# A change to a kernel

A Trainium2 kernel in Tile. Each change is traced through the code before it is run; then its result is given, and at the end why.

## The inputs

From the reference program:

~~~python
D_MODEL = 2048
BATCH = 1
SEQ = 256
DEPTH = 1
N_BRANCH = 4
BRANCH_WIDTH = D_MODEL // 4
LRU_WIDTH = BRANCH_WIDTH
LRU_BLOCKS = 8
LRU_BLOCK_DIM = LRU_WIDTH // LRU_BLOCKS
LRU_CONV = 4
LRU_C = 8.0
POOL_WIDTH = BRANCH_WIDTH
POOL_WINDOWS = (2, 4, 8, 16)
POOL_GROUPS = 4
POOL_GROUP_DIM = POOL_WIDTH // POOL_GROUPS
SCONV_WIDTH = BRANCH_WIDTH
SCONV_K = 3
ATTN_HEADS = 8
HEAD_DIM = BRANCH_WIDTH // ATTN_HEADS
ATTN_WIDTH = ATTN_HEADS * HEAD_DIM
Q_BLOCK = 128
D_FF = 4 * D_MODEL
EPS = 1e-6
IN_SIZES = (LRU_WIDTH, POOL_WIDTH, 3 * SCONV_WIDTH, 3 * ATTN_WIDTH, ATTN_HEADS, N_BRANCH * D_MODEL)
N_IN = sum(IN_SIZES)
HEAD_DIM_2 = 128
DIL_GROUPS = ((128, 1), (512, 4), (2048, 16))
HEADS_PER_DIL_GROUP = 4
N_HEADS_A = HEADS_PER_DIL_GROUP * len(DIL_GROUPS)
N_HEADS_B = 4
WIDTH_A = N_HEADS_A * HEAD_DIM_2
WIDTH_B = N_HEADS_B * HEAD_DIM_2
A_OUT = HEADS_PER_DIL_GROUP * HEAD_DIM_2
D_IN = 3 * WIDTH_A + 3 * WIDTH_B + 2 * D_MODEL
D_FF_2 = 5632
CONV_WIDTH = 3
def setup_inputs(seed=0):
    out = dict(first_inputs(seed))
    for name, value in second_inputs(seed + 1).items():
        if name != "x":
            out[name + "_2"] = value
    return out
def setup_inputs(seed=0):
    import zlib
    import numpy as np
    out = dict(_drawn_inputs(seed))
    spreads = {}
    factors = {'lru_br': 40.266, 'lru_bi': 28.859, 'q_norm_g': 4.137, 'k_norm_g': 4.253, 'conv_b_2': 8.0}
    for name, (base, spread) in spreads.items():
        noise = np.random.default_rng([zlib.crc32(name.encode()), seed]).standard_normal(out[name].shape)
        drawn = base * np.exp(spread * noise) if base else spread * noise
        out[name] = __import__('jax').numpy.asarray(drawn.astype(out[name].dtype))
    for name, factor in factors.items():
        out[name] = (out[name] * factor).astype(out[name].dtype)
    return out
~~~

## The kernel

This version passes the check below. Parts that the changes do not touch are left out, as marked.

~~~python
import math
from contextlib import ExitStack
import numpy as np
import concourse.bass as bass
import concourse.tile as tile
from concourse import mybir
from concourse._compat import with_exitstack
F32 = mybir.dt.float32
F32R = mybir.dt.float32r
AF = mybir.ActivationFunctionType
ALU = mybir.AluOpType
P = 128
SEQ = 256
# ... lines 14 to 18 left out
FF2 = 5632
C1 = [8] * 8
C2 = [8, 8, 8, 8, 6, 6]
# ... lines 22 to 29 stand in the diff
    a = w.reshape(k // (gk * P), gk, P, n // (nb * P), nb * P)
    return np.ascontiguousarray(a.transpose(3, 0, 2, 1, 4)).reshape(-1, P, gk * nb * P)
def _chunk_units(w, chunks):
# ... lines 33 to 39 left out
VEC = {}
def _vec_layout():
    o = 0
    for name, n in (
        ("norm_mix_g", 16), ("norm_mlp_g", 16), ("lru_w", 16), ("lru_b", 4), ("lru_br", 4),
        ("lru_bi", 4), ("lru_lam", 4), ("pool_scale", 4), ("sconv_w", 12), ("q_g", 1), ("k_g", 1),
        ("forget_b", 1), ("g_mix_pre_2", 16), ("g_mix_post_2", 16), ("g_ffn_pre_2", 16),
        ("g_ffn_post_2", 16), ("conv_w_2", 264), ("conv_b_2", 88),
# ... lines 48 to 51 left out
NVEC = _vec_layout()
def _pack(inp):
# ... lines 54 to 79 left out
    wr, wi = i["lru_wr"][0], i["lru_wi"][0]
# ... lines 81 to 91 left out
    def head(m, h):
# ... lines 93 to 112 left out
    vec = np.zeros((P, NVEC), np.float32)
# ... lines 114 to 137 left out
def _consts():
# ... lines 139 to 166 left out
    for g, (win, dil) in enumerate(((128, 1), (512, 4), (2048, 16))):
# ... lines 168 to 175 left out
    m[:, 256:384] = (r[None, :] > r[:, None])
    m[:, 384:512] = -(r[:, None] > r[None, :]).astype(np.float32)
    m[:, 512:640] = -1.0
# ... lines 179 to 192 stand in the diff
        pool = lambda name, **kw: ctx.enter_context(tc.tile_pool(name=name, **kw))
        self.cp = pool("cp", bufs=1)
        self.wp = pool("wp", bufs=1)
# ... lines 196 to 202 stand in the diff
        return self.gp.tile(list(shape), dt, name=f"g{self.n}", tag="g", bufs=NGRAN)
    def tmp(self, shape=(P, 2, SEQ), dt=F32, tag="t", bufs=3):
        self.n += 1
        return self.tp.tile(list(shape), dt, name=f"t{self.n}", tag=tag, bufs=bufs)
    def small(self, n=2):
        self.n += 1
        return self.tp.tile([P, n], F32, name=f"s{self.n}", tag="s", bufs=24)
    def ps(self):
        self.n += 1
        return self.pp.tile([P, 512], F32, name=f"m{self.n}", tag="m", bufs=4)
    def load(self, src):
        t = self.gran(src.shape)
        self.nc.sync.dma_start(t, src)
        return t
# ... lines 217 to 304 stand in the diff
            x = g.hl[kt]
            first, last = kt == 0, kt == g.nkt - 1
            if g.kind == "as":
                for t in range(2):
                    xh, xl = x[:, t * P:(t + 1) * P], x[:, SEQ + t * P:SEQ + (t + 1) * P]
                    o = g.ps[:, t, :]
                    nc.tensor.matmul(o, xh, hi[:, j * w:(j + 1) * w], start=first, stop=False)
                    nc.tensor.matmul(o, xh, lo[:, j * w:(j + 1) * w], start=False, stop=False)
                    nc.tensor.matmul(o, xl, hi[:, j * w:(j + 1) * w], start=False, stop=last)
                continue
            for b in range(g.nb):
                o = g.ps[:, b, :]
                h = hi[:, j * w + b * P:j * w + (b + 1) * P]
                l = lo[:, j * w + b * P:j * w + (b + 1) * P]
                if g.kind == "fold":
                    o = o[:, 0:SEQ]
                    nc.tensor.matmul(o, h, x[:, 0:SEQ], start=first, stop=False)
                    nc.tensor.matmul(o, h, x[:, SEQ:], start=False, stop=False)
                    nc.tensor.matmul(o, l, x[:, 0:SEQ], start=False, stop=last)
# ... lines 324 to 342 stand in the diff
            nc.scalar.copy(hl[:, 0:SEQ], src)
            nc.vector.tensor_tensor(hl[:, SEQ:], src, hl[:, 0:SEQ], op=ALU.subtract)
# ... lines 345 to 371 stand in the diff
        acc = st["acc"]
        ps = self.ps()
        for t in range(2):
            for h in range(2):
                nc.tensor.matmul(ps[:, 2 * t:2 * t + 2], acc[:, h, t * P:(t + 1) * P], self.ones[:, 0:2],
# ... lines 377 to 382 left out
        st["tok"] = y
        yield
        b = self.gran((P, 2, P))
# ... lines 386 to 390 left out
        row = self.gran()
        nc.scalar.copy(row[:, 0], ps2[:, 0:SEQ])
        nc.scalar.copy(row[:, 1], ps2[:, 0:SEQ])
        st["row"] = row
# ... lines 395 to 401 left out
    def prologue(self, dma):
        nc, a = self.nc, self.a
        self.vecs = self.cp.tile([P, NVEC], F32, name="vecs")
        nc.sync.dma_start(self.vecs, a["vec"])
        x = [self.gran() for _ in range(8)]
        ax = a["x"].rearrange("p (t n s) -> p t n s", n=2, s=SEQ)
        def loadx(q):
            for t in range(2 * q, 2 * q + 2):
                nc.sync.dma_start(x[t], ax[:, t])
        loadx(0)
        dma()
        base = self.cp.tile([P, a["c_base"].shape[1]], F32, name="base")
        nc.sync.dma_start(base, a["c_base"])
        loadx(1)
        loadx(2)
        dma()
        loadx(3)
        self.ident = base[:, 0:P]
        self.ones = base[:, P:2 * P]
        self.inv = base[:, 2 * P:2 * P + 16]
        self.selw = base[:, 2 * P + 16:2 * P + 160]
        self.hmask = base[:, 2 * P + 160:2 * P + 168]
        self.st1 = {}
        def prep():
            for t in range(8):
                for j in range(2):
# ... lines 428 to 444 stand in the diff
        self.xn1 = xn = []
        st = None
        self.x = [None] * 8
        qk, f, v, xs = [], [], [], []
        self.y = [[None] * 4 for _ in range(4)]
        done = {"n": 0}
        def side(gen):
            def wrapped():
                yield from gen
                done["n"] += 1
            self.side.append(wrapped())
# ... lines 456 to 464 stand in the diff
                        side(fn())
            return evac
        def evac_f(ps):
# ... lines 468 to 481 stand in the diff
            return [[(ap[g * per + j], nk) for j in range(per)] for g in range(ap.shape[0] // per)]
        lru = lambda: self.lru(xs)
# ... lines 484 to 495 stand in the diff
        self.merged = merged = []
        macc = {}
# ... lines 498 to 510 stand in the diff
                else:
                    nc.vector.tensor_tensor(g, ps[:, :, 0:SEQ], g, op=ALU.mult)
                    nc.vector.tensor_tensor(macc[j], macc[j], g, op=ALU.add)
                if k == 0 and j >= 6:
                    ax = a["x"].rearrange("p (t n s) -> p t n s", n=2, s=SEQ)
# ... lines 516 to 526 stand in the diff
        AHEAD = 2
        for j in range(8 + AHEAD):
            for k in range(4):
                if j < 8:
                    G.append(Group("ws", 2, gu[4 * j + k], xn, evac_gate(j, k)))
                jb = j - AHEAD
                if jb >= 0:
                    need = (lambda: done["n"] == NSIDE) if jb == 0 else None
                    G.append(Group("fold", 2, bu[4 * jb + k], self.y[k], evac_branch(jb, k), need))
        del G[-1:-1]
        self.st2 = {}
# ... lines 538 to 549 stand in the diff
        for t, u in enumerate(us(a["w_out"], 2, 8)):
            G.append(Group("ws", 2, u, merged, evac_out(t)))
        hid = [[] for _ in C1]
        self.st3 = {}
# ... lines 554 to 579 stand in the diff
        up = us(a["w_up"], 2, 8)
        downs, o = [], 0
        for c, n in enumerate(C1):
            row = []
            for t in range(8):
                e = P * n * 256
                row.append([(a["w_down"][o:o + e].rearrange("(p e) -> p e", p=P), n)])
                o += e
            downs.append(row)
        ui = 0
        for c in range(len(C1) + 1):
            if c < len(C1):
                for _ in range(C1[c] // 2):
                    G.append(Group("ws", 2, up[ui], u1, evac_up(c)))
                    ui += 1
            if c > 0:
                for t in range(8):
                    G.append(Group("ws", 2, downs[c - 1][t], hid[c - 1], evac_down(c - 1, t)))
        return G
    def lru(self, xs):
        nc = self.nc
        w2 = self.wlru
        lam, _ = VEC["lru_lam"][0], 0
# ... lines 603 to 606 left out
        nc.scalar.activation(e, e, AF.Exp, scale=-1.0)
        nc.scalar.activation(e, e, AF.Ln, bias=1.0)
# ... lines 609 to 613 left out
        us = []
        for i in range(2):
            x = xs[i]
            u = self.gran()
            for j in range(2):
                t = 2 * i + j
                nc.vector.tensor_scalar(u[:, j], x[:, j], self.vec("lru_w", 12 + t), self.vec("lru_b", t),
                                        op0=ALU.mult, op1=ALU.add)
                for k in range(1, 4):
                    nc.vector.scalar_tensor_tensor(u[:, j, k:], x[:, j, :SEQ - k], self.vec("lru_w", (3 - k) * 4 + t),
                                                   u[:, j, k:], op0=ALU.mult, op1=ALU.add)
                yield
            us.append(u)
        rs, gs = [], []
        for i in range(2):
            pr, pi = self.ps(), self.ps()
            for j in range(2):
                t = 2 * i + j
                nc.tensor.matmul(pr[:, j * SEQ:(j + 1) * SEQ], w2[0][:, t * P:(t + 1) * P], us[i][:, j], start=True, stop=True)
                nc.tensor.matmul(pi[:, j * SEQ:(j + 1) * SEQ], w2[1][:, t * P:(t + 1) * P], us[i][:, j], start=True, stop=True)
            yield
            r, g = self.gran(), self.gran()
            for j in range(2):
                t = 2 * i + j
                nc.scalar.activation(r[:, j], pr[:, j * SEQ:(j + 1) * SEQ], AF.Sigmoid, bias=self.vec("lru_br", t))
                nc.scalar.activation(g[:, j], pi[:, j * SEQ:(j + 1) * SEQ], AF.Sigmoid, bias=self.vec("lru_bi", t))
            nc.vector.tensor_tensor(us[i], us[i], g, op=ALU.mult)
# ... lines 641 to 643 left out
        for i in range(2):
            for j in range(2):
                t = 2 * i + j
                nc.scalar.activation(gs[i][:, j], rs[i][:, j], AF.Tanh, scale=c8[:, t:t + 1])
                nc.scalar.activation(rs[i][:, j], rs[i][:, j], AF.Exp, scale=c8[:, t:t + 1])
            yield
# ... lines 650 to 656 stand in the diff
                yield
        for i in range(2):
            nc.scalar.activation(gs[i], gs[i], AF.Sqrt)
        yield
# ... lines 661 to 667 stand in the diff
        xs[0] = xs[1] = None
    def emit_y(self, k, t, src, scale=None):
        hl = self.hl_tile()
        self.split_act(hl, src, scale)
        self.y[k][t] = hl
    def pool(self, xs, half):
        nc = self.nc
        x = xs[2 + half]
        for j in range(2):
            g = 2 * half + j
            src = x[:, j]
            s = None
            for d in range(g + 1):
                k = 1 << d
                n = self.gran((P, SEQ))
                nc.vector.tensor_tensor(n[:, k:], src[:, k:], src[:, :SEQ - k], op=ALU.add)
                nc.vector.tensor_copy(n[:, 0:k], src[:, 0:k])
                src = n
# ... lines 686 to 692 stand in the diff
            nc.vector.tensor_tensor(pl[:, 0:win - 1], e[:, 0:win - 1], x[:, j, 0:win - 1], op=ALU.subtract)
            yield
            ps = self.ps()
            nc.tensor.matmul(ps[:, 0:SEQ], self.wpool[:, g * P:(g + 1) * P], pl, start=True, stop=True)
            yield
            self.emit_y(1, g, ps[:, 0:SEQ], self.vec("pool_scale", g))
            yield
        xs[2 + half] = None
    def sconv(self, xs, half):
        nc = self.nc
        a, b, c = xs[4 + 3 * half], xs[5 + 3 * half], xs[6 + 3 * half]
        flat = [a[:, 0], a[:, 1], b[:, 0], b[:, 1], c[:, 0], c[:, 1]]
# ... lines 705 to 711 stand in the diff
            yield
            for k in (1, 2):
                nc.vector.scalar_tensor_tensor(o[:, k:], v[:, :SEQ - k], self.vec("sconv_w", (2 - k) * 4 + t),
# ... lines 715 to 721 left out
    def attn1(self, qk, f, v):
# ... lines 723 to 727 left out
        nc.vector.tensor_scalar(z, z, self.vec("forget_b"), None, op0=ALU.add)
        nc.scalar.activation(sc, z, AF.Abs)
        nc.scalar.activation(sc, sc, AF.Exp, scale=-1.0)
# ... lines 731 to 737 stand in the diff
        yield
        L, X = lx[:, 0], lx[:, 1]
        nc.vector.tensor_copy(L[0:8], sc[0:8])
# ... lines 741 to 744 left out
        ps = self.ps()
        for t in range(4):
            sq = self.tmp()
            nc.scalar.activation(sq, qk[t], AF.Square)
# ... lines 749 to 753 left out
        vv, r = self.gran(), self.gran()
# ... lines 755 to 760 left out
        nc.vector.tensor_scalar(q8, self.vec("q_g"), 0.125, None, op0=ALU.mult)
        yield
        for t in range(4):
# ... lines 764 to 769 left out
            g = q8 if t < 2 else self.vec("k_g")
            nc.vector.scalar_tensor_tensor(qk[t].rearrange("p n s -> p (n s)"), qk[t].rearrange("p n s -> p (n s)"), g,
                                           ps, op0=ALU.mult, op1=ALU.mult)
            yield
        for t in range(4):
            q, k = qk[t // 2][:, t % 2], qk[2 + t // 2][:, t % 2]
# ... lines 776 to 803 left out
            for hh in range(2):
                pt = yield from self.transp(es[hh])
# ... lines 806 to 812 left out
    def softmax(self, S, mask, scale):
# ... lines 814 to 816 left out
        for i, (lo, hi) in enumerate(((0, P), (P, 384))):
            nc.vector.tensor_tensor_reduce(out=e[:, lo:hi], in0=S[:, lo:hi], in1=mask[:, lo:hi], scale=scale,
# ... lines 819 to 822 left out
        for i, (lo, hi) in enumerate(((0, P), (P, 384))):
            nc.scalar.activation(e[:, lo:hi], e[:, lo:hi], AF.Exp, bias=ng[:, i:i + 1], accum_out=sm[:, i:i + 1])
        return e, sm
    def rowscale(self, e, r):
        for i, (lo, hi) in enumerate(((0, P), (P, 384))):
            self.nc.vector.tensor_scalar(e[:, lo:hi], e[:, lo:hi], r[:, i:i + 1], None, op0=ALU.mult)
    def transp(self, e):
        nc = self.nc
        ps = self.ps()
# ... lines 832 to 834 left out
        pt = self.gran((P, 384))
        nc.vector.tensor_copy(pt, ps[:, 0:384])
        yield
        return pt
    def pv(self, y, v, pt, first, last):
        nc = self.nc
        nc.tensor.matmul(y[:, 0:SEQ], v[:, 0], pt[:, 0:SEQ], start=first, stop=False)
        nc.tensor.matmul(y[:, P:SEQ], v[:, 1], pt[:, SEQ:384], start=False, stop=last)
    def block2(self):
        nc, a = self.nc, self.a
        G = []
        xn, st = self.xn2, self.st3
# ... lines 847 to 849 left out
        def side(gen):
            def wrapped():
                yield from gen
                done["n"] += 1
            self.side.append(wrapped())
        def us(ap, per, nk):
# ... lines 856 to 862 stand in the diff
                o = self.gran((P, 512))
                nc.scalar.activation(o, ps[:, t], AF.Copy, scale=st["tok"][:, t:t + 1])
                v.append(o)
# ... lines 866 to 874 stand in the diff
                    cur.clear()
                    return
                s = (i - 4) // 3
                if len(cur) == 1:
                    bms[s] = [self.load(a["c_bm"][4 * g + s]) for g in range(3)]
                if len(cur) == 3:
                    side(self.dil(s, list(cur), v, bms.pop(s)))
                    cur.clear()
            return evac
        vu = us(a["w2_v"], 4, 4)
        qu = us(a["w2_qk"], 2, 8)
        G.append(Group("as", 4, vu[0], xn, evac_v))
        for i in range(4):
            G.append(Group("ws", 2, qu[i], xn, evac_qk(i)))
        for i in range(1, 4):
            G.append(Group("as", 4, vu[i], xn, evac_v))
        for i in range(4, 16):
            G.append(Group("ws", 2, qu[i], xn, evac_qk(i)))
        gate, macc = {}, {}
        merged = []
# ... lines 895 to 907 stand in the diff
                else:
# ... lines 909 to 918 stand in the diff
        for j in range(8 + AHEAD):
            for k in range(2):
                if j < 8:
                    G.append(Group("ws", 2, gu[2 * j + k], xn, evac_gate(j, k)))
                jb = j - AHEAD
                if jb >= 0:
                    need = (lambda: done["n"] == 8) if jb == 0 else None
                    G.append(Group("fold", 2, bu[2 * jb + k], self.y2[k], evac_branch(jb, k), need))
        mix = [None] * 8
        st4, st5, st6 = {}, {}, {}
        u2, ph = [], []
        e = [None] * 8
        def post(src, sta, gname, then):
            yield from self.rstd(sta)
            for t in range(8):
                row = sta["row"]
                nc.vector.tensor_tensor(src[t], src[t], row, op=ALU.mult)
# ... lines 936 to 962 stand in the diff
        for t, u in enumerate(us(a["w2_out"], 2, 8)):
            G.append(Group("ws", 2, u, merged, evac_out(t)))
        pt = []
# ... lines 966 to 978 stand in the diff
        hid = [[] for _ in C2]
# ... lines 980 to 1013 stand in the diff
        def evac_down(c, t):
# ... lines 1015 to 1025 stand in the diff
        up = us(a["w2_up"], 2, 8)
        downs, o = [], 0
        for c, n in enumerate(C2):
            row = []
            for t in range(8):
                el = P * n * 256
                row.append([(a["w2_down"][o:o + el].rearrange("(p e) -> p e", p=P), n)])
                o += el
            downs.append(row)
        ui = 0
        for c in range(len(C2) + 1):
            if c < len(C2):
                for _ in range(C2[c]):
                    G.append(Group("ws", 2, up[ui], u2, evac_up(c, ui)))
                    ui += 1
            if c > 0:
                for t in range(8):
                    G.append(Group("ws", 2, downs[c - 1][t], hid[c - 1], evac_down(c - 1, t)))
        for t in range(4, 8):
# ... lines 1045 to 1053 stand in the diff
            return evac
        for t, u in enumerate(us(a["w2_pg"], 2, 8)):
            G.append(Group("ws", 2, u, ph, evac_pg(t)))
        return G
    def stick(self, h, qk, v):
        nc = self.nc
        q, k = qk[:, 0], qk[:, 1]
# ... lines 1061 to 1067 left out
        e, z = self.gran((P, 384)), self.gran((P, 384))
        nc.scalar.activation(e, S[:, 0:384], AF.Abs, scale=SCALE2)
        nc.scalar.activation(e, e, AF.Exp, scale=-1.0)
        nc.scalar.activation(e, e, AF.Ln, bias=1.0)
        nc.vector.tensor_scalar(z, S[:, 0:384], SCALE2, None, op0=ALU.mult)
        yield
        sp = self.gran((P, 384))
        nc.vector.scalar_tensor_tensor(e, z, 0.0, e, op0=ALU.max, op1=ALU.add)
        nc.vector.tensor_tensor(sp, e, mask, op=ALU.mult)
        nc.vector.tensor_tensor(z, z, e, op=ALU.subtract)
        yield
        ps = self.ps()
# ... lines 1080 to 1092 left out
        hl = self.hl_tile()
        self.split_act(hl, y[:, 0:SEQ])
        self.y2[1][h] = hl
    def dil(self, s, qks, v, bms):
# ... lines 1097 to 1131 left out
        for g in range(3):
            pt = yield from self.transp(es[g])
# ... lines 1134 to 1138 left out
        hl = self.hl_tile()
# ... lines 1140 to 1142 left out
def body(ctx: ExitStack, tc: tile.TileContext, a, out):
    b = Builder(tc, ctx, a, out)
    ctx.enter_context(tc.manual_schedule())
    groups = b.block1()
# ... lines 1147 to 1160 left out
~~~

## The check

Each version is built for the chip and then run in the instruction-level simulator with its race detector on. The run must end, and the outputs must be finite and agree with the reference within bounds. A version can fail by a data race, a semaphore race, a deadlock, NaN or inf, wrong values, a read of memory that it has not written, or a refusal by the build. The simulator fills memory that was never written with NaN and refuses most reads of bytes that still belong to an earlier tile. Tile gives a tile its slot at its first write; tiles of one tag take their slots in the order in which the code first writes them, while other ready work may be reordered; a deadlock over slots is found when the kernel is built.

## Change 1, to the kernel above

~~~diff
--- before.py
+++ after.py
@@ -22,8 +22,9 @@
 HD2 = 128
 SCALE2 = 1.0 / math.sqrt(HD2)
 NRAW = 3
-NSPLIT = 7
-NGRAN = 55
+NHI = 7
+NLO = 6
+NGRAN = 54
 WIDTH = 2
 def _units(w, gk, nb):
     k, n = w.shape
@@ -179,14 +180,17 @@
     c["c_stick"] = m
     return c
 class Group:
-    def __init__(self, kind, nb, units, hl, evac, need=None):
+    def __init__(self, kind, nb, units, hl, evac, need=None, pair=False):
         self.kind, self.nb, self.units, self.hl, self.evac = kind, nb, units, hl, evac
-        self.need = need
+        self.need, self.pair = need, pair
         self.nkt = sum(k for _, k in units)
+class Unit:
+    def __init__(self, ap, width):
+        self.ap, self.width = ap, width
 class Slot:
-    def __init__(self, g, u, k0, nk, gk0, first, last):
+    def __init__(self, g, u, k0, nk, gk0):
         self.g, self.u, self.k0, self.nk, self.gk0 = g, u, k0, nk, gk0
-        self.first, self.last = first, last
+        self.first = self.last = False
 class Builder:
     def __init__(self, tc, ctx, a, out):
         self.tc, self.nc, self.a, self.out = tc, tc.nc, a, out
@@ -196,7 +200,7 @@
         self.gp = pool("gp", bufs=1)
         self.tp = pool("tp", bufs=1)
         self.pp = pool("pp", bufs=1, space=bass.MemoryType.PSUM)
-        self.side = []
+        self.side, self.late = [], []
         self.n = 0
     def gran(self, shape=(P, 2, SEQ), dt=F32):
         self.n += 1
@@ -217,88 +221,95 @@
     def vec(self, name, j=0):
         o, n = VEC[name]
         return self.vecs[:, o + j:o + j + 1]
+    def slots(self, groups):
+        out, units, i = [], [], 0
+        while i < len(groups):
+            take = groups[i:i + 2] if groups[i].pair else groups[i:i + 1]
+            i += len(take)
+            lists = []
+            for g in take:
+                gk, mine = 0, []
+                for ap, nk in g.units:
+                    width = nk * g.nb * P
+                    step = -(-nk // -(-width // 1024))
+                    u = Unit(ap, width)
+                    for k in range(0, nk, step):
+                        n = min(step, nk - k)
+                        mine.append(Slot(g, u, k, n, gk))
+                        gk += n
+                    u.last = mine[-1]
+                mine[0].first = mine[-1].last = True
+                lists.append(mine)
+            for j in range(max(len(m) for m in lists)):
+                out += [m[j] for m in lists if j < len(m)]
+        for s in out:
+            if s.u not in units:
+                units.append(s.u)
+        return out, units
     def run(self, groups):
         nc = self.nc
-        slots, units = [], []
-        for g in groups:
-            gk = 0
-            ns = 0
-            for ap, nk in g.units:
-                width = nk * g.nb * P
-                parts = -(-width // 1024)
-                ui = len(units)
-                units.append((ap, width))
-                step = -(-nk // parts)
-                k = 0
-                while k < nk:
-                    n = min(step, nk - k)
-                    slots.append(Slot(g, ui, k, n, gk, ns == 0, False))
-                    ns += 1
-                    gk += n
-                    k += n
-            slots[-1].last = True
-        raws, halves = {}, {}
-        st = {"dma": 0, "split": 0}
+        slots, units = self.slots(groups)
+        st = {"dma": 0, "hi": 0, "lo": 0}
         def dma():
-            u = st["dma"]
-            if u >= len(units):
+            if st["dma"] == len(units):
                 return
-            ap, width = units[u]
-            t = self.wp.tile([P, width], F32, name=f"wr{u}", tag="raw", bufs=NRAW)
-            nc.sync.dma_start(t, ap)
-            raws[u] = t
+            u = units[st["dma"]]
             st["dma"] += 1
-        def split():
-            i = st["split"]
-            if i >= len(slots):
+            self.n += 1
+            u.t = self.wp.tile([P, u.width], F32, name=f"wr{self.n}", tag="raw", bufs=NRAW)
+            nc.sync.dma_start(u.t, u.ap)
+        def hi():
+            if st["hi"] == len(slots):
                 return
-            s = slots[i]
+            s = slots[st["hi"]]
+            st["hi"] += 1
             w = s.g.nb * P
-            src = raws[s.u][:, s.k0 * w:(s.k0 + s.nk) * w]
-            hi = self.wp.tile([P, s.nk * w], F32R, name=f"wh{i}", tag="hi", bufs=NSPLIT)
-            lo = self.wp.tile([P, s.nk * w], F32R, name=f"wl{i}", tag="lo", bufs=NSPLIT)
-            nc.scalar.copy(hi, src)
-            nc.vector.tensor_tensor(lo, src, hi, op=ALU.subtract)
-            halves[i] = (hi, lo)
-            st["split"] += 1
-            if i + 1 == len(slots) or slots[i + 1].u != s.u:
-                del raws[s.u]
+            s.src = s.u.t[:, s.k0 * w:(s.k0 + s.nk) * w]
+            self.n += 1
+            s.hi = self.wp.tile([P, s.nk * w], F32R, name=f"wh{self.n}", tag="hi", bufs=NHI)
+            nc.scalar.copy(s.hi, s.src)
+        def lo():
+            if st["lo"] == len(slots):
+                return
+            s = slots[st["lo"]]
+            st["lo"] += 1
+            w = s.g.nb * P
+            self.n += 1
+            s.lo = self.wp.tile([P, s.nk * w], F32R, name=f"wl{self.n}", tag="lo", bufs=NLO)
+            nc.vector.tensor_tensor(s.lo, s.src, s.hi, op=ALU.subtract)
+            if s.u.last is s:
                 dma()
-        self.units = units
-        for pre in self.prologue(dma):
-            pass
+        self.prologue(dma)
         while st["dma"] < NRAW:
             dma()
-        for _ in range(NSPLIT - 1):
-            split()
+        hi()
+        for i in range(NHI - 1):
+            if st["hi"] < NHI - 1:
+                hi()
+            if st["lo"] < NLO - 1:
+                lo()
             self.pump()
-            self.pump()
-        prev = None
-        for i, s in enumerate(slots):
+        ended = []
+        for s in slots:
             g = s.g
-            if s.first and g.need:
-                while not g.need():
-                    self.pump_one()
-            hls = g.hl
-            while len(hls) < s.gk0 + s.nk:
-                self.pump_one()
+            while len(g.hl) < s.gk0 + s.nk or (s.first and g.need and not g.need()):
+                assert self.late or self.side
+                self.pump()
             if s.first:
                 self.n += 1
                 g.ps = self.pp.tile([P, 2, 512], F32, name=f"mm{self.n}", tag="mm", bufs=2)
-            self.matmuls(s, halves.pop(i))
-            if s.first and prev is not None:
-                prev.evac(prev.ps)
-                prev.ps = None
-            if s.last:
-                prev = g
+            self.matmuls(s)
+            new = [e for e in (x.evac(x.ps) for x in ended) if self.step(e)]
             self.pump()
-            split()
-        prev.evac(prev.ps)
-        while self.side:
-            self.pump_one()
-    def matmuls(self, s, hl):
-        nc, g = self.nc, s.g
-        hi, lo = hl
+            hi()
+            lo()
+            self.late += [e for e in new if self.step(e)]
+            ended = [g] if s.last else []
+        self.late += [e.evac(e.ps) for e in ended]
+        while self.late or self.side:
+            self.pump()
+    def matmuls(self, s):
+        nc, g, hi, lo = self.nc, s.g, s.hi, s.lo
         w = g.nb * P
         for j in range(s.nk):
             kt = s.gk0 + j
@@ -324,19 +335,17 @@
                 else:
                     nc.tensor.matmul(o, h, x, start=first, stop=False)
                     nc.tensor.matmul(o[:, SEQ:], l, x[:, 0:SEQ], start=False, stop=last)
-    def pump_one(self, k=0):
-        g = self.side[k]
+    def step(self, g):
         try:
             next(g)
             return True
         except StopIteration:
-            del self.side[k]
             return False
     def pump(self):
-        k = 0
-        for _ in range(WIDTH):
-            if k < len(self.side):
-                k += self.pump_one(k)
+        self.late = [g for g in self.late if self.step(g)]
+        head = self.side[:WIDTH]
+        keep = [g for g in head if self.step(g)]
+        self.side = keep + self.side[len(head):]
     def split_act(self, hl, src, scale=None):
         nc = self.nc
         if scale is None:
@@ -345,27 +354,46 @@
         else:
             nc.scalar.activation(hl[:, 0:SEQ], src, AF.Copy, scale=scale)
             nc.vector.scalar_tensor_tensor(hl[:, SEQ:], src, scale, hl[:, 0:SEQ], op0=ALU.mult, op1=ALU.subtract)
+    def split_to(self, lst, srcs):
+        nc = self.nc
+        hls = []
+        for src, g in srcs:
+            hl = self.hl_tile()
+            if g is None:
+                nc.scalar.copy(hl[:, 0:SEQ], src)
+            else:
+                nc.scalar.activation(hl[:, 0:SEQ], src, AF.Copy, scale=g)
+            hls.append(hl)
+        yield
+        for (src, g), hl in zip(srcs, hls):
+            if g is None:
+                nc.vector.tensor_tensor(hl[:, SEQ:], src, hl[:, 0:SEQ], op=ALU.subtract)
+            else:
+                nc.vector.scalar_tensor_tensor(hl[:, SEQ:], src, g, hl[:, 0:SEQ], op0=ALU.mult, op1=ALU.subtract)
+            lst.append(hl)
     def hl_tile(self):
         return self.gran((P, 2 * SEQ), F32R)
     def sum_ps(self, ps, dst, nb=2):
         nc = self.nc
         t = self.tmp()
         nc.scalar.copy(t[:, 0:nb], ps[:, 0:nb, SEQ:])
+        yield
         nc.vector.tensor_tensor(dst, ps[:, 0:nb, 0:SEQ], t[:, 0:nb], op=ALU.add)
     def add_ps(self, ps, acc):
         nc = self.nc
         t = self.tmp()
         nc.scalar.copy(t, ps[:, :, SEQ:])
+        yield
         nc.vector.tensor_tensor(acc, acc, t, op=ALU.add)
         nc.vector.tensor_tensor(acc, acc, ps[:, :, 0:SEQ], op=ALU.add)
     def sq_acc(self, st, src):
         nc = self.nc
+        t = self.gran() if st.get("acc") is None else self.tmp()
+        nc.scalar.activation(t, src, AF.Square)
+        yield
         if st.get("acc") is None:
-            st["acc"] = self.gran()
-            nc.scalar.activation(st["acc"], src, AF.Square)
+            st["acc"] = t
         else:
-            t = self.tmp()
-            nc.scalar.activation(t, src, AF.Square)
             nc.vector.tensor_tensor(st["acc"], st["acc"], t, op=ALU.add)
     def rstd(self, st):
         nc = self.nc
@@ -428,17 +456,17 @@
                     hl = self.hl_tile()
                     self.split_act(hl, x[t][:, j], self.vec("norm_mix_g", 2 * t + j))
                     self.xn1.append(hl)
-                self.sq_acc(self.st1, x[t])
-                yield
+                yield
+            for t in range(8):
+                yield from self.sq_acc(self.st1, x[t])
             yield from self.rstd(self.st1)
             x.clear()
         self.side.append(prep())
-        yield
     def normed(self, st, ps, dst, nb=2):
-        self.sum_ps(ps, dst, nb)
+        yield from self.sum_ps(ps, dst, nb)
+        while "row" not in st:
+            yield
         self.nc.vector.tensor_tensor(dst, dst, st["row"][:, 0:nb], op=ALU.mult)
-    def need_row(self, st):
-        return lambda: "row" in st
     def block1(self):
         nc, a = self.nc, self.a
         G = []
@@ -456,9 +484,7 @@
         def proj(lst, starts):
             def evac(ps):
                 t = self.gran()
-                while "row" not in self.st1:
-                    self.pump_one()
-                self.normed(self.st1, ps, t)
+                yield from self.normed(self.st1, ps, t)
                 lst.append(t)
                 for n, fn in starts:
                     if len(lst) == n:
@@ -468,14 +494,16 @@
             t = self.gran()
             self.selt = [self.load(a["c_selt"][:, i * 512:(i + 1) * 512]) for i in range(2)]
             self.caus = self.load(a["c_caus"])
-            self.normed(self.st1, ps, t[:, 0:1], 1)
+            yield from self.normed(self.st1, ps, t[:, 0:1], 1)
             f.append(t)
+            side(self.attn1(qk, f, v))
         def evac_v(ps):
+            while "tok" not in self.st1:
+                yield
             for t in range(2):
                 o = self.gran((P, 512))
                 nc.scalar.activation(o, ps[:, t], AF.Copy, scale=self.st1["tok"][:, t:t + 1])
                 v.append(o)
-            side(self.attn1(qk, f, v))
             self.wlru = [self.load(a["w_lru"][:, i * 512:(i + 1) * 512]) for i in range(2)]
             self.wpool = self.load(a["w_pool"])
         def us(ap, per, nk):
@@ -484,12 +512,12 @@
         starts = [(2, lru)] + [(3 + g // 2, (lambda g=g: self.pool(xs, g, g + 1))) for g in (1, 3)]
         starts = [(2, lru), (3, lambda: self.pool(xs, 0)), (4, lambda: self.pool(xs, 1))]
         starts += [(7, lambda: self.sconv(xs, 0)), (10, lambda: self.sconv(xs, 1))]
+        for u in us(a["w_v"], 4, 4):
+            G.append(Group("as", 4, u, xn, evac_v))
         for u in us(a["w_qk"], 2, 8):
             G.append(Group("ws", 2, u, xn, proj(qk, [])))
         for u in us(a["w_f"], 1, 16):
             G.append(Group("ws", 1, u, xn, evac_f))
-        for u in us(a["w_v"], 4, 4):
-            G.append(Group("as", 4, u, xn, evac_v))
         for u in us(a["w_xs"], 2, 8):
             G.append(Group("ws", 2, u, xn, proj(xs, starts)))
         gate = {}
@@ -498,13 +526,14 @@
         def evac_gate(j, k):
             def evac(ps):
                 t = self.gran()
-                self.normed(self.st1, ps, t)
+                yield from self.normed(self.st1, ps, t)
                 gate[j, k] = t
             return evac
         def evac_branch(j, k):
             def evac(ps):
                 g = gate.pop((j, k))
                 nc.scalar.activation(g, g, AF.Sigmoid)
+                yield
                 if k == 0:
                     macc[j] = self.gran()
                     nc.vector.tensor_tensor(macc[j], ps[:, :, 0:SEQ], g, op=ALU.mult)
@@ -516,11 +545,9 @@
                     for q in range(4 * j - 24, 4 * j - 20):
                         self.x[q] = self.load(ax[:, q])
                 if k == 3:
+                    yield
                     m = macc.pop(j)
-                    for b in range(2):
-                        hl = self.hl_tile()
-                        self.split_act(hl, m[:, b])
-                        merged.append(hl)
+                    yield from self.split_to(merged, [(m[:, b], None) for b in range(2)])
             return evac
         NSIDE = 6
         gu, bu = us(a["w_gate"], 2, 8), us(a["w_branch"], 1, 4)
@@ -538,12 +565,10 @@
         u1 = []
         def evac_out(t):
             def evac(ps):
-                self.add_ps(ps, self.x[t])
-                for b in range(2):
-                    hl = self.hl_tile()
-                    self.split_act(hl, self.x[t][:, b], self.vec("norm_mlp_g", 2 * t + b))
-                    u1.append(hl)
-                self.sq_acc(self.st2, self.x[t])
+                yield from self.add_ps(ps, self.x[t])
+                yield
+                yield from self.split_to(u1, [(self.x[t][:, b], self.vec("norm_mlp_g", 2 * t + b)) for b in range(2)])
+                yield from self.sq_acc(self.st2, self.x[t])
                 if t == 7:
                     self.side.append(self.rstd(self.st2))
             return evac
@@ -554,26 +579,19 @@
         self.xn2 = []
         def evac_up(c):
             def evac(ps):
-                while "row" not in self.st2:
-                    self.pump_one()
-                s = self.tmp()
-                self.normed(self.st2, ps, s)
-                h = self.tmp()
+                s, h = self.tmp(tag="v", bufs=4), self.tmp(tag="v", bufs=4)
+                yield from self.normed(self.st2, ps, s)
                 nc.vector.scalar_tensor_tensor(h, s, 0.0, s, op0=ALU.max, op1=ALU.mult)
-                for b in range(2):
-                    hl = self.hl_tile()
-                    self.split_act(hl, h[:, b])
-                    hid[c].append(hl)
+                yield
+                yield from self.split_to(hid[c], [(h[:, b], None) for b in range(2)])
             return evac
         def evac_down(c, t):
             def evac(ps):
-                self.add_ps(ps, self.x[t])
+                yield from self.add_ps(ps, self.x[t])
                 if c == len(C1) - 1:
-                    for b in range(2):
-                        hl = self.hl_tile()
-                        self.split_act(hl, self.x[t][:, b], self.vec("g_mix_pre_2", 2 * t + b))
-                        self.xn2.append(hl)
-                    self.sq_acc(self.st3, self.x[t])
+                    yield
+                    yield from self.split_to(self.xn2, [(self.x[t][:, b], self.vec("g_mix_pre_2", 2 * t + b)) for b in range(2)])
+                    yield from self.sq_acc(self.st3, self.x[t])
                     if t == 7:
                         self.side.append(self.rstd(self.st3))
             return evac
@@ -650,7 +668,7 @@
         for i in range(2):
             for j in range(2):
                 th = gs[i][:, j]
-                d = self.tmp((P, SEQ), tag="h", bufs=2)
+                d = self.tmp((P, SEQ), tag="h", bufs=3)
                 nc.vector.tensor_scalar(d, th, -1.0, 1.0, op0=ALU.mult, op1=ALU.add)
                 nc.vector.reciprocal(d, d)
                 nc.vector.scalar_tensor_tensor(th, th, -2.0, d, op0=ALU.mult, op1=ALU.mult)
@@ -661,7 +679,7 @@
         for i in range(2):
             nc.vector.tensor_tensor(us[i], us[i], gs[i], op=ALU.mult)
             for j in range(2):
-                h = self.tmp((P, SEQ), tag="h", bufs=2)
+                h = self.tmp((P, SEQ), tag="h", bufs=3)
                 nc.vector.tensor_tensor_scan(h, rs[i][:, j], us[i][:, j], 0.0, op0=ALU.mult, op1=ALU.add)
                 self.emit_y(0, 2 * i + j, h)
                 yield
@@ -686,7 +704,7 @@
                 if d % 2:
                     yield
             win = 2 << g
-            pl = self.tmp((P, SEQ), tag="h", bufs=2)
+            pl = self.tmp((P, SEQ), tag="h", bufs=3)
             nc.vector.scalar_tensor_tensor(pl, src, 1.0 / win, x[:, j], op0=ALU.mult, op1=ALU.subtract)
             e = self.small(16)
             nc.vector.tensor_tensor(e[:, 0:win - 1], src[:, 0:win - 1], self.inv[:, 0:win - 1], op=ALU.mult)
@@ -705,7 +723,7 @@
         for j in range(2):
             t = 2 * half + j
             gb, gc, xc = flat[3 * j:3 * j + 3]
-            v = self.tmp((P, SEQ), tag="h", bufs=2)
+            v = self.tmp((P, SEQ), tag="h", bufs=3)
             o = self.gran((P, SEQ))
             nc.vector.tensor_tensor(v, gc, xc, op=ALU.mult)
             nc.vector.tensor_scalar(o, v, self.vec("sconv_w", 8 + t), None, op0=ALU.mult)
@@ -731,7 +749,7 @@
         nc.scalar.activation(sc, sc, AF.Ln, bias=1.0)
         nc.vector.scalar_tensor_tensor(z, z, 0.0, sc, op0=ALU.min, op1=ALU.subtract)
         lx = self.gran()
-        one = self.tmp((P, SEQ), tag="h", bufs=2)
+        one = self.tmp((P, SEQ), tag="h", bufs=3)
         nc.vector.memset(one, 1.0)
         nc.vector.tensor_tensor_scan(sc, one, z, 0.0, op0=ALU.mult, op1=ALU.add)
         nc.vector.memset(lx, 0.0)
@@ -856,7 +874,7 @@
             return [[(ap[g * per + j], nk) for j in range(per)] for g in range(ap.shape[0] // per)]
         def evac_v(ps):
             while "tok" not in st:
-                self.pump_one()
+                yield
             if not v:
                 self.stick_c = [self.load(a["c_stick"][:, 0:512]), self.load(a["c_stick"][:, 512:640])]
             for t in range(2):
@@ -866,9 +884,7 @@
         def evac_qk(i):
             def evac(ps):
                 t = self.gran()
-                while "row" not in st:
-                    self.pump_one()
-                self.normed(st, ps, t)
+                yield from self.normed(st, ps, t)
                 cur.append(t)
                 if i < 4:
                     side(self.stick(i, t, v))
@@ -895,13 +911,14 @@
         def evac_gate(j, k):
             def evac(ps):
                 t = self.gran()
-                self.normed(st, ps, t)
+                yield from self.normed(st, ps, t)
                 gate[j, k] = t
             return evac
         def evac_branch(j, k):
             def evac(ps):
                 g = gate.pop((j, k))
                 nc.scalar.activation(g, g, AF.Sigmoid)
+                yield
                 if k == 0:
                     macc[j] = self.gran()
                     nc.vector.tensor_tensor(macc[j], ps[:, :, 0:SEQ], g, op=ALU.mult)
@@ -909,10 +926,8 @@
                     nc.vector.tensor_tensor(g, ps[:, :, 0:SEQ], g, op=ALU.mult)
                     m = macc.pop(j)
                     nc.vector.tensor_tensor(m, m, g, op=ALU.add)
-                    for b in range(2):
-                        hl = self.hl_tile()
-                        self.split_act(hl, m[:, b])
-                        merged.append(hl)
+                    yield
+                    yield from self.split_to(merged, [(m[:, b], None) for b in range(2)])
             return evac
         AHEAD = 4
         gu, bu = us(a["w2_gate"], 2, 8), us(a["w2_branch"], 1, 4)
@@ -936,27 +951,26 @@
                 for b in range(2):
                     nc.vector.scalar_tensor_tensor(self.x[t][:, b], src[t][:, b], self.vec(gname, 2 * t + b),
                                                    self.x[t][:, b], op0=ALU.mult, op1=ALU.add)
-                then(t)
-                yield
+                yield
+                yield from then(t)
         def then_ffn(t):
-            for b in range(2):
-                hl = self.hl_tile()
-                self.split_act(hl, self.x[t][:, b], self.vec("g_ffn_pre_2", 2 * t + b))
-                u2.append(hl)
-            self.sq_acc(st5, self.x[t])
+            yield from self.split_to(u2, [(self.x[t][:, b], self.vec("g_ffn_pre_2", 2 * t + b)) for b in range(2)])
         def mixpost():
             yield from post(mix, st4, "g_mix_post_2", then_ffn)
             mix.clear()
+            for t in range(8):
+                yield from self.sq_acc(st5, self.x[t])
             yield from self.rstd(st5)
         def evac_out(t):
             def evac(ps):
                 mix[t] = self.gran()
-                self.sum_ps(ps, mix[t])
-                self.sq_acc(st4, mix[t])
+                yield from self.sum_ps(ps, mix[t])
+                yield
+                yield from self.sq_acc(st4, mix[t])
                 if t == 4:
                     e[0] = self.load(a["p"].rearrange("p (n s) -> p n s", n=2))
                 if t == 6:
-                    split_p(e[0])
+                    yield from self.split_to(pt, [(e[0][:, b], None) for b in range(2)])
                 if t == 7:
                     self.side.append(mixpost())
             return evac
@@ -966,13 +980,8 @@
         def evac_ple(t):
             def evac(ps):
                 e[t] = self.gran()
-                self.sum_ps(ps, e[t])
-            return evac
-        def split_p(raw):
-            for b in range(2):
-                hl = self.hl_tile()
-                self.split_act(hl, raw[:, b])
-                pt.append(hl)
+                yield from self.sum_ps(ps, e[t])
+            return evac
         pu = us(a["w2_ple"], 1, 2)
         for t in range(4):
             G.append(Group("ws", 2, pu[t], pt, evac_ple(t)))
@@ -980,34 +989,35 @@
         f = [None] * 8
         def evac_up(c, i):
             def evac(ps):
-                while "row" not in st5:
-                    self.pump_one()
-                s = self.tmp()
-                self.normed(st5, ps, s)
-                v2 = self.tmp()
+                s, v2 = self.tmp(tag="v", bufs=4), self.tmp(tag="v", bufs=4)
+                yield from self.normed(st5, ps, s)
+                yield
+                w = lambda b, k: self.vec("conv_w_2", (2 * i + b) * 3 + k)
                 for b in range(2):
-                    w = lambda k: self.vec("conv_w_2", (2 * i + b) * 3 + k)
-                    nc.scalar.activation(v2[:, b], s[:, b], AF.Identity, scale=w(2), bias=self.vec("conv_b_2", 2 * i + b))
+                    nc.scalar.activation(v2[:, b], s[:, b], AF.Identity, scale=w(b, 2),
+                                         bias=self.vec("conv_b_2", 2 * i + b))
+                yield
+                for b in range(2):
                     for k in (1, 2):
-                        nc.vector.scalar_tensor_tensor(v2[:, b, k:], s[:, b, :SEQ - k], w(2 - k), v2[:, b, k:],
+                        nc.vector.scalar_tensor_tensor(v2[:, b, k:], s[:, b, :SEQ - k], w(b, 2 - k), v2[:, b, k:],
                                                        op0=ALU.mult, op1=ALU.add)
                 gt, val = v2[:, 0], v2[:, 1]
-                t = self.tmp((P, SEQ), tag="h", bufs=2)
+                yield
+                t = self.tmp((P, SEQ), tag="h", bufs=3)
                 nc.scalar.activation(t, gt, AF.Square)
+                yield
                 nc.vector.tensor_scalar(t, t, 0.044715, 1.0, op0=ALU.mult, op1=ALU.add)
                 nc.vector.tensor_tensor(t, t, gt, op=ALU.mult)
+                nc.vector.tensor_tensor(val, val, gt, op=ALU.mult)
+                yield
                 nc.scalar.activation(t, t, AF.Sigmoid, scale=2.0 * math.sqrt(2.0 / math.pi))
-                nc.vector.tensor_tensor(val, val, gt, op=ALU.mult)
+                yield
                 nc.vector.tensor_tensor(t, t, val, op=ALU.mult)
-                hl = self.hl_tile()
-                self.split_act(hl, t)
-                hid[c].append(hl)
+                yield
+                yield from self.split_to(hid[c], [(t, None)])
             return evac
         def then_ple(t):
-            for b in range(2):
-                hl = self.hl_tile()
-                self.split_act(hl, self.x[t][:, b])
-                ph.append(hl)
+            yield from self.split_to(ph, [(self.x[t][:, b], None) for b in range(2)])
         def ffnpost():
             yield from post(f, st6, "g_ffn_post_2", then_ple)
             f.clear()
@@ -1015,11 +1025,12 @@
             def evac(ps):
                 if c == 0:
                     f[t] = self.gran()
-                    self.sum_ps(ps, f[t])
+                    yield from self.sum_ps(ps, f[t])
                 else:
-                    self.add_ps(ps, f[t])
+                    yield from self.add_ps(ps, f[t])
                 if c == len(C2) - 1:
-                    self.sq_acc(st6, f[t])
+                    yield
+                    yield from self.sq_acc(st6, f[t])
                     if t == 7:
                         self.side.append(ffnpost())
             return evac
@@ -1045,9 +1056,10 @@
             G.append(Group("ws", 2, pu[t], pt, evac_ple(t)))
         def evac_pg(t):
             def evac(ps):
-                s = self.tmp()
-                self.sum_ps(ps, s)
+                s = self.tmp(tag="v", bufs=4)
+                yield from self.sum_ps(ps, s)
                 nc.scalar.activation(s, s, AF.Sigmoid)
+                yield
                 nc.vector.tensor_tensor(s, s, e[t], op=ALU.mult)
                 nc.vector.tensor_tensor(self.x[t], self.x[t], s, op=ALU.add)
                 nc.sync.dma_start(self.out.rearrange("p (t n s) -> p t n s", n=2, s=SEQ)[:, t], self.x[t])
~~~

### Trace

1. The hunks in order.
- Constants: NSPLIT 7 becomes NHI 7 and NLO 6; NGRAN 55 becomes 54.
- `Group`, `Unit`, `Slot`: a `pair` flag (never set) and first/last set later. `Builder` gains `late`.
- `run`: `hi` and `lo` written separately (tags "hi", "lo"); evacuations become generators kept in `self.late`, over "mm" with 2 slots.
- `split_to`, `sum_ps`, `add_ps`, `sq_acc`, `normed`: yields between the ACT and DVE halves; tag "t", 3 slots.
- `prep`: squares after all the splits.
- Block 1: v goes first, attn1 starts from `evac_f`, evacuations yield.
- Tag "h" 2 to 3; new tag "v", 4 slots, in `evac_up` and `evac_pg`.
- Block 2: the same conversions, with `post`, `then_ffn` and `evac_up` in many steps.

2. Weight halves. Before the loop, `hi` runs 6 times and `lo` 5. Trip 0 writes hi 6 and lo 5 after slot 0's matmuls; trip 1 writes hi 7, reusing slot 0, whose matmuls and subtract are already emitted. Lo 6 likewise reuses lo 0. `lo` trails `hi` by one, so each subtract reads an emitted half. A raw reload follows the unit's last `lo` through `if s.u.last is s`. Closed.

3. PSUM. Can a tile be rewritten before its evacuation? `evac_v` waits for "tok" before reading. Group v has 4 units of width 2048, hence 8 slots. Prep takes 8 split steps and 8 square steps, and reaches rstd at step 17. Six pumps precede the loop, so step 17 falls at slot 10. The third group writes "mm" at slot 12, after the rstd matmuls. Lines 377 to 382 are left out, but a further yield there would still leave those matmuls ahead in the PE stream or very near it. Elsewhere `normed` reads ps before waiting for "row", so the bank does not depend on the row. A fold group of one slot gets two steps of its evacuation in the next slot, which covers its read. Tile supplies the semaphores. Closed as far as printed.

4. List order and `gate.pop`. Late generators step in list order and each evacuation kind has a fixed number of steps, so `hid`, `merged` and `u1` stay ordered. gate(j,k) finishes groups before its branch. In `sq_acc`, groups are at least two slots apart, so acc is set first. These close.

5. SBUF bytes, from printed tags: gran 54 × 2048 = 110592; raw 24576; hi 28672; lo 24576; t 6144; v 8192; h 3072; s about 24 × 64 = 1536. That is 207360, plus the constants: vecs at least 499 × 4 = 1996 and base at least 424 × 4 = 1696, giving 211052. Usable space on the Trainium skill's SBUF page is about 208 KiB, 212992. Full NVEC and c_base widths are partly left out, so the sum is tight but shows no overflow.

6. Tag "v" while st5's row is pending. With R yields in rstd, u2 is complete at mixpost step R+17 and the row arrives by 2R+25. Up groups write s at steps R+19, R+23, R+27, R+31. Printed code shows one yield, so three s tiles come first, then the first v2 in the fourth slot. The second v2 waits for DVE work of the first generator, which does not need later ACT work. No cycle follows for small R.

7. Granules with 54 slots. Each `gran` takes one slot of 2 KiB whatever its shape. Block 1 at gate(7,3): xn1 16, y 16, gates 9, macc 1, merged 10, row 1, total 53. That fits.

8. Block 2 during `downs[1]`, emitted after chunk 2's up groups (C2 = 8, 8, 8, 8, 6, 6; each up group appends one hl tile):
- `self.x`: 8, still needed by the residual in ffnpost.
- `u2`: 16, read by every later up group.
- `f`: 8, created by the downs of chunk 0 and accumulated to the end.
- `e[0..3]`: 4, from the early ple groups, read only in `evac_pg`.
- `pt`: 2, read again by ple groups 4 to 7 after the downs.
- st5 "row": 1, read by later `normed` calls.
- `hid[1]`: 8, read by all eight down groups of chunk 1.
- `hid[2]`: 8, all of which are written before those downs end.
The sum is 8+16+8+4+2+1+8+8 = 55. This agrees with the old constant 55, which it fills exactly; the new constant is 54.

9. Could `hid[1]` be released before the eighth `hid[2]` tile is written? `downs[1]` has 8 groups of 2 slots, 16 slots. The last up evacuation of chunk 2 starts at down slot 0 and reaches `split_to`'s `nc.scalar.copy(hl[:, 0:SEQ], src)` about 7 trips later, near down slot 7. Every `hid[1]` tile stays live until down group 7's matmuls, slots 14 and 15. So the 55th first write needs a slot freed only there.

10. Does PE reach slot 15 while that ACT copy waits? Slot 15's hi copy is emitted on ACT about 6 trips ahead of its matmul, after the blocked copy. Sooner still, "mm" has 2 slots: later down groups need `add_ps`'s `nc.scalar.copy(t, ps[:, :, SEQ:])` for earlier ones, also ACT work after the blocked copy. The Trainium skill's PSUM page states that the ScalarE queue is strict FIFO. The body runs under `tc.manual_schedule()`, so the emitted order stands: ACT waits for PE and PE waits for ACT. At chunk 0's downs the total is 54 with `f[0..6]` and just fits, so chunk 1's downs are the first place to break. Chunk 2's downs, with hid[2] and hid[3], repeat the sum of 55.

11. Forecast: the semantics of the reordering hold, but the granule pool is one short of a count that every printed line supports. The cycle over gran slots is met at build time, before any value is computed. The only doubt is how freely the scheduler moves ACT work around the blocked copy.

Verdict before the run: it deadlocks (chance of passing: 13 in 100).

### Result

The version deadlocked.

~~~text
DeadlockException: Deadlock detected!
Tile g3532_21949 (needed by I-21950, InstTensorCopy from kernel.py::363) is waiting for a slot of tag 'g' of pool 'gp' (bufs=54); all of that tag's slots are held by g2990_18574, g2991_18576, g3004_18634, g3010_18653, g3020_18688, g3027_18708, g3028_18710, g3029_18717, g3030_18719, g3032_18743, g3034_18746, g3035_18748, g3039_18762, g3040_18764, g3041_18787, g3042_18789, g3045_18800, g3046_18802, g3047_18825, g3048_18827, g3052_18840, g3053_18842, g3096_19086, g3226_19966, g3242_20073, g3258_20180, g3274_20287, g3290_20394, g3306_20501, g3320_20582, g3325_20613, g3330_20638, g3338_20690, g3343 [cut]
Tile wr3539_21979 (needed by I-21980, InstDMACopy from kernel.py::260) is waiting for a slot of tag 'raw' of pool 'wp' (bufs=3); all of that tag's slots are held by wr3515_21825, wr3524_21880, wr3531_21929.
Tile mm3542_22003 (needed by I-22004, InstMatmult from kernel.py::336) is waiting for a slot of tag 'mm' of pool 'pp' (bufs=2); all of that tag's slots are held by mm3527_21905, mm3535_21955.
If the tiles on a line above must be live at the same time, raise bufs= for their tag or give some of them another tag.
  line 1168, in kernel: with tile.TileContext(nc) as tc:
~~~

## Trying a fix

Steps 8 to 10 found it: `g3532_21949`, waited for by the copy at `kernel.py::363`, is the eighth `hid[2]` tile, the 55th on 54 slots of tag `g`; raw and `mm` waits follow. Doing `pu[3]` after the downs removes `e[3]` without an SBUF byte, unlike a 55th slot.

~~~diff
--- before.py
+++ after.py
@@ -984,5 +984,5 @@
             return evac
         pu = us(a["w2_ple"], 1, 2)
-        for t in range(4):
+        for t in range(3):
             G.append(Group("ws", 2, pu[t], pt, evac_ple(t)))
         hid = [[] for _ in C2]
@@ -1053,5 +1053,5 @@
                 for t in range(8):
                     G.append(Group("ws", 2, downs[c - 1][t], hid[c - 1], evac_down(c - 1, t)))
-        for t in range(4, 8):
+        for t in range(3, 8):
             G.append(Group("ws", 2, pu[t], pt, evac_ple(t)))
         def evac_pg(t):
~~~

The downs of chunks 1 and 2 now need 8+16+8+3+2+1+8+8 = 54 granules, exactly the pool. `e[3]` is written after `u2` is free and before `evac_pg(3)` reads it, and `pt` lives on for it. SBUF stays at the trace's 211052 bytes plus unseen constant widths. The zero slack, that space total, and races or values that the build stop hid remain the risks; a pass is likely. Chance of passing: 83 in 100.

The patched version passed the check.

The pass confirms that 54 slots hold the order once `pu[3]` runs after the downs; the patched version was not run on a chip. The patch cures the fault for the check by taking one granule out of the fullest point. It gives up one ple group of PE work before the up groups, and every converted evacuation stays. The count fills the pool exactly, so the downs of chunks 1 and 2 have no slack.

## Why change 1 failed

The rule comes from the build: a first write whose tag has no free slot waits for a last use, and the order fails if that use stands behind the write. The need comes from the code, and it is 55 granules. Before the change `NGRAN = 55` met the same count exactly, and that protected these lines.

On a chip. The build stops while the instructions are being ordered, so no program exists and nothing reaches a chip.

The trace in hindsight. Steps 8 to 10 decided it, and they hold: the granule count, the late last use of `hid[1]`, and the ACT order that closes the cycle through "mm".

One clause of step 4 is false: "each evacuation kind has a fixed number of steps". `normed` loops `while "row" not in st`, and `evac_down` adds steps in its last chunk. Generators that already wait in `late` step in list order. A new one takes its second step after the side work of its trip, so a row that arrives just there could let it pass an older one. The pass shows correct values for this timing, not a guarantee for another.

Steps 3 and 6 rest on the left-out lines of `rstd`, and step 5 on partly printed widths. The patched version built with 54 slots, so the SBUF total fits, and its run showed no second fault.

To carry over. When a change cuts the slots of a shared tag, or lets its tiles live longer, add up every tile of that tag live at the fullest point, including small ones kept for a far later reader. Compare the sum with bufs, and check whether the engine that frees a slot queues behind the write that needs it.
